# Split the last gate block of the final layer into two half-width passes, with its own norm and store path

A Trainium2 kernel in Tile, reviewed for correctness before it was run.

## The reference

~~~python
import jax, jax.numpy as jnp
from jax import lax
import numpy as np
D_MODEL = 1024
BATCH = 1
SEQ = 512
DEPTH = 2
N_MIXERS = 2
N_HEADS = 16
HEAD_DIM = D_MODEL // N_HEADS
Q_BLOCK = 128
CONV_WIDTH = 3
D_FF = 4 * D_MODEL
PLE_DIM = 256
N_ATTN = (DEPTH + 1) // 2
N_CONV = DEPTH // 2
RMS_EPS = 1e-6
NEG_INF = -1e30
kernel_name = "fox_shortconv_hybrid_trunk"
def rmsnorm(x, g):
    xf = x.astype(jnp.float32)
    y = xf * lax.rsqrt(jnp.mean(xf * xf, axis=-1, keepdims=True) + RMS_EPS)
    return (y * g.astype(jnp.float32)).astype(x.dtype)
def fox_attention(h, w_in, b_f, w_out):
    B, S, D = h.shape
    proj = h @ w_in
    q = proj[..., :D].reshape(B, S, N_HEADS, HEAD_DIM).transpose(0, 2, 1, 3)
    k = proj[..., D:2 * D].reshape(B, S, N_HEADS, HEAD_DIM).transpose(0, 2, 1, 3)
    v = proj[..., 2 * D:3 * D].reshape(B, S, N_HEADS, HEAD_DIM).transpose(0, 2, 1, 3)
    q = q * jnp.asarray(HEAD_DIM ** -0.5, q.dtype)
    f_logit = (proj[..., 3 * D:] + b_f).astype(jnp.float32)
    log_f = jax.nn.log_sigmoid(f_logit)
    c = lax.cumsum(log_f, axis=1).transpose(0, 2, 1)
    k_pos = jnp.arange(S)
    def q_block(i):
        start = i * Q_BLOCK
        qb = lax.dynamic_slice_in_dim(q, start, Q_BLOCK, axis=2)
        cb = lax.dynamic_slice_in_dim(c, start, Q_BLOCK, axis=2)
        s = jnp.einsum('bhqd,bhkd->bhqk', qb, k, preferred_element_type=jnp.float32)
        s = s + cb[..., :, None] - c[..., None, :]
        q_pos = start + jnp.arange(Q_BLOCK)
        s = jnp.where(k_pos[None, :] <= q_pos[:, None], s, NEG_INF)
        pr = jax.nn.softmax(s, axis=-1)
        return jnp.einsum('bhqk,bhkd->bhqd', pr.astype(v.dtype), v)
    o = lax.map(q_block, jnp.arange(S // Q_BLOCK))
    o = o.transpose(1, 0, 3, 2, 4).reshape(B, S, D)
    return o @ w_out
def short_conv(h, w_in, conv_w, w_out):
    D = h.shape[-1]
    proj = h @ w_in
    b_gate = proj[..., :D]
    c_gate = proj[..., D:2 * D]
    u = proj[..., 2 * D:]
    z = c_gate * u
    zc = lax.conv_general_dilated(
        z, conv_w[:, None, :].astype(z.dtype), window_strides=(1,),
        padding=[(CONV_WIDTH - 1, 0)],
        dimension_numbers=('NWC', 'WIO', 'NWC'),
        feature_group_count=D)
    return (b_gate * zc) @ w_out
def sq_relu_mlp(h, w_up, w_down):
    return jnp.square(jax.nn.relu(h @ w_up)) @ w_down
def setup_inputs(seed: int = 0) -> dict:
    key = jax.random.key(seed)
    ks = jax.random.split(key, 14)
    f32 = jnp.float32
    nrm = lambda k, shape, scale: jax.random.normal(k, shape, f32) * scale
    x = jax.random.normal(ks[0], (BATCH, SEQ, D_MODEL), f32)
    p = jax.random.normal(ks[1], (DEPTH, BATCH, SEQ, PLE_DIM), f32)
    norm_g = 1.0 + nrm(ks[2], (DEPTH, 6, D_MODEL), 0.05)
    w_attn_in = nrm(ks[3], (N_ATTN, D_MODEL, 3 * D_MODEL + N_HEADS), D_MODEL ** -0.5)
    b_forget = 2.0 + nrm(ks[4], (N_ATTN, N_HEADS), 0.5)
    w_attn_out = nrm(ks[5], (N_ATTN, D_MODEL, D_MODEL), D_MODEL ** -0.5)
    w_conv_in = nrm(ks[6], (N_CONV, D_MODEL, 3 * D_MODEL), D_MODEL ** -0.5)
    conv_w = nrm(ks[7], (N_CONV, CONV_WIDTH, D_MODEL), CONV_WIDTH ** -0.5)
    w_conv_out = nrm(ks[8], (N_CONV, D_MODEL, D_MODEL), D_MODEL ** -0.5)
    w_mlp_up = nrm(ks[9], (DEPTH, D_MODEL, D_FF), D_MODEL ** -0.5)
    w_mlp_down = nrm(ks[10], (DEPTH, D_FF, D_MODEL), D_FF ** -0.5)
    w_ple_proj = nrm(ks[11], (DEPTH, PLE_DIM, D_MODEL), PLE_DIM ** -0.5)
    w_ple_gate = nrm(ks[12], (DEPTH, D_MODEL, D_MODEL), D_MODEL ** -0.5)
    return {"x": x, "p": p, "norm_g": norm_g, "w_attn_in": w_attn_in,
            "b_forget": b_forget, "w_attn_out": w_attn_out, "w_conv_in": w_conv_in,
            "conv_w": conv_w, "w_conv_out": w_conv_out, "w_mlp_up": w_mlp_up,
            "w_mlp_down": w_mlp_down, "w_ple_proj": w_ple_proj, "w_ple_gate": w_ple_gate}
def reference(x, p, norm_g, w_attn_in, b_forget, w_attn_out, w_conv_in, conv_w,
              w_conv_out, w_mlp_up, w_mlp_down, w_ple_proj, w_ple_gate):
    for i in range(DEPTH):
        g = norm_g[i]
        hn = rmsnorm(x, g[0])
        j = i // N_MIXERS
        if i % N_MIXERS == 0:
            m = fox_attention(hn, w_attn_in[j], b_forget[j], w_attn_out[j])
        else:
            m = short_conv(hn, w_conv_in[j], conv_w[j], w_conv_out[j])
        x = x + rmsnorm(m, g[1])
        f = sq_relu_mlp(rmsnorm(x, g[2]), w_mlp_up[i], w_mlp_down[i])
        x = x + rmsnorm(f, g[3])
        gate = jax.nn.sigmoid(rmsnorm(x, g[4]) @ w_ple_gate[i])
        e = (p[i] @ w_ple_proj[i]) * gate
        x = x + rmsnorm(e, g[5])
    return x
_drawn_inputs = setup_inputs
def setup_inputs(seed=0):
    import zlib
    import numpy as np
    out = dict(_drawn_inputs(seed))
    spreads = {}
    factors = {}
    for name, (base, spread) in spreads.items():
        noise = np.random.default_rng([zlib.crc32(name.encode()), seed]).standard_normal(out[name].shape)
        drawn = base * np.exp(spread * noise) if base else spread * noise
        out[name] = __import__('jax').numpy.asarray(drawn.astype(out[name].dtype))
    for name, factor in factors.items():
        out[name] = (out[name] * factor).astype(out[name].dtype)
    return out
~~~

## The kernel before

This version passed the check below.

~~~python
from contextlib import ExitStack
import concourse.bass as bass
import concourse.tile as tile
from concourse import mybir
from concourse._compat import with_exitstack
from concourse.masks import make_identity
F32 = mybir.dt.float32
F32R = mybir.dt.float32r
AF = mybir.ActivationFunctionType
ALU = mybir.AluOpType
PSUM = bass.MemoryType.PSUM
DRAM = bass.MemoryType.DRAM
P = 128
D = 1024
S = 512
H = 16
HD = 64
FF = 4096
KT = D // P
NB = S // P
EPS = 1e-6
NEG = -1e30
PUT_OFF = 46000
LAG = 2
AHEAD = 2
STACK = 6
PAGES = 70
RAWS = 14
LEAD = 1
V_CHUNKS = ((768, 272), (0, 512), (512, 256))
SOON = 8
O_SOON = 1
FEW = 4
BLOCKS = ((0, 0), (1, 0), (0, 1), (1, 1), (2, 1), (3, 1), (2, 0), (3, 0))
EARLY = 4
BY_HAND = 2
SCORED = 12
LEFT = 10
LATE = 0
WARM = 16
PLE_OFF = 34000
PRODUCTS = {
    1: ("A11", "B11"), 2: ("A12", "B21"), 3: ("S4", "B22"), 4: ("A22", "T4"),
    5: ("S1", "T1"), 6: ("S2", "T2"), 7: ("S3", "T3"),
}
STEPS = (1, 2, 4, 5, 6, 7, 3)
class Pair:
    def __init__(self, hi, lo):
        self.hi, self.lo = hi, lo
    def at(self, view):
        return Pair(view(self.hi), view(self.lo))
@with_exitstack
def trunk(ctx: ExitStack, tc, g4T, x, xT, pT, g, g0T, wv, wqk, bf, wo, wci, cw, wco, wup, wdn, wpp, wpg, out):
    nc = tc.nc
    pool = lambda name, bufs, **k: ctx.enter_context(tc.tile_pool(name=name, bufs=bufs, **k))
    consts = pool("consts", 1)
    raws = pool("raws", RAWS)
    normed = pool("normed", 1)
    pages = pool("pages", PAGES)
    small = pool("small", 8)
    psum = pool("psum", 8, space=PSUM)
    dram = pool("dram", 1, space=DRAM)
    def page(name, dtype=F32):
        return pages.tile([P, S], dtype, tag="pg", name=name)
    def bank(name):
        return psum.tile([P, S], F32, tag="ps", name=name)
    def stat(name, n=1, dtype=F32):
        return small.tile([P, n], dtype, tag=f"st{n}", name=name, bufs=32 if n == 1 else 8)
    ident = consts.tile([P, P], F32, tag="ident", name="ident")
    make_identity(nc, ident)
    junk = consts.tile([P, S], F32, tag="junk", name="junk")
    neg_half = consts.tile([P, 1], F32, tag="neg_half", name="neg_half")
    nc.gpsimd.memset(neg_half, -0.5)
    g4_cols = []
    loads, order, where, ready, fetched, begun = [], [], {}, {}, [], [0]
    derived = {}
    def plan(key, src):
        where[key] = len(order)
        order.append((key, len(loads)))
        loads.append(src)
    def plan_down(l, gr):
        at = {}
        for name, r, c in (("B11", 0, 0), ("B21", 1, 0), ("B12", 0, 1), ("B22", 1, 1)):
            for p in range(2):
                at[name, p] = len(loads)
                loads.append(wdn[l, c, 4 * gr + 2 * p + r])
        for i in STEPS:
            name = PRODUCTS[i][1]
            for p in range(2):
                where["dn", l, gr, name, p] = len(order)
                order.append((("dn", l, gr, name, p), at if name[0] == "T" else at[name, p]))
        derived[l, gr] = at
    def fetch(upto):
        while len(fetched) < min(upto, len(loads)):
            n = len(fetched)
            raw = raws.tile([P, S], F32, tag="raw", name=f"raw{n}")
            fetched.append(raw)
            src = loads[n]
            nc.sync.dma_start(raw[:, : src.shape[-1]], src)
    def derive(l, gr):
        at = derived.pop((l, gr))
        fetch(max(at.values()) + 1)
        B = {key: fetched[n][:, :S] for key, n in at.items()}
        for p in range(2):
            for name, a, b in (("T1", "B12", "B11"), ("T3", "B22", "B12"), ("T2", "B22", "T1"),
                               ("T4", "B21", "T2")):
                t = page(f"{name}_{l}_{gr}_{p}")
                derived[l, gr, name, p] = t
                B[name, p] = t[:, :S]
                nc.gpsimd.tensor_tensor(out=B[name, p], in0=B[a, p], in1=B[b, p], op=ALU.subtract)
    def prepare(upto):
        while begun[0] < min(upto, len(order)):
            n = begun[0]
            begun[0] += 1
            key, at = order[n]
            if key[0] == "dn" and key[1:3] in derived:
                derive(*key[1:3])
            hi, lo = page(f"wh{n}", F32R), page(f"wl{n}", F32R)
            if isinstance(at, dict):
                raw, eng, w = derived.pop(key[1:]), nc.gpsimd, S
            else:
                fetch(at + 1)
                raw, eng, w = fetched[at], nc.vector, loads[at].shape[-1]
                fetched[at] = None
            if key[0] == "pg":
                c = g4_cols[key[1]][:, key[3] : key[3] + 1]
                nc.scalar.mul(hi[:, :w], raw[:, :w], c)
                nc.vector.scalar_tensor_tensor(
                    out=lo[:, :w], in0=raw[:, :w], scalar=c, in1=hi[:, :w].bitcast(F32),
                    op0=ALU.mult, op1=ALU.subtract,
                )
            else:
                split(hi[:, :w], lo[:, :w], raw[:, :w], eng)
            ready[key] = Pair(hi[:, :w], lo[:, :w])
    def wide(*key, soon=SOON):
        prepare(where[key] + 1 + soon)
        return ready[key]
    def narrow(*key, k, c, soon=SOON):
        c += k % 2 * 256
        return wide(*key, k // 2, soon=soon).at(lambda u: u[:, c : c + P])
    for l in range(2):
        if l == 0:
            for c, (_, width) in enumerate(V_CHUNKS):
                for k in range(KT * width // 512 if width < 272 else KT):
                    plan(("v", c, k), wv[c][k])
            for i in range(KT):
                for j in range(4):
                    plan(("qk", i, j), wqk[i, j])
            for k in range(KT):
                for n in range(2):
                    plan(("o", n, k), wo[n, k])
        else:
            for i in range(0, KT, 2):
                for s, key in enumerate((("cu", i), ("b", i), ("cu", i + 1))):
                    for j in range(4):
                        plan((*key, j), wci[3 * (i // 2) + s, j])
            for n in range(2):
                for k in range(KT):
                    plan(("co", n, k), wco[n, k])
        for gr in range(8):
            for i in range(2):
                for j in range(4):
                    plan(("up", l, 2 * gr + i, j), wup[l, 2 * gr + i, j])
            if gr < 7:
                plan_down(l, gr)
                continue
            for n in range(2):
                for f in range(4):
                    plan(("dn", l, gr, n, f), wdn[l, n, 4 * gr + f])
        for k in range(2):
            plan(("p", l, k), pT[l, :, k, :])
        for n in range(2):
            for k in range(2):
                plan(("pp", l, n, k), wpp[l, n, k])
        for n in range(2):
            for k in range(KT):
                plan(("pg", l, n, k), wpg[l, n, k])
    streamed, later = [0], []
    def put_off(key, work, columns=PUT_OFF):
        later.append((streamed[0] + columns, key, work))
    def due():
        while later and later[0][0] <= streamed[0]:
            later.pop(0)[2]()
    def need(*keys):
        while any(k in keys for _, k, _ in later):
            later.pop(0)[2]()
    def mm3(ps, a, b, start, stop):
        nc.tensor.matmul(ps, a.hi, b.hi, start=start, stop=False)
        nc.tensor.matmul(ps, a.hi, b.lo, start=False, stop=False)
        nc.tensor.matmul(ps, a.lo, b.hi, start=False, stop=stop)
        streamed[0] += 3 * ps.shape[-1]
        due()
    def split(hi, lo, src, eng=nc.vector):
        nc.scalar.copy(hi, src)
        eng.tensor_tensor(out=lo, in0=src, in1=hi.bitcast(F32), op=ALU.subtract)
    def split_by(hi, lo, src, by):
        nc.scalar.mul(hi, src, by)
        nc.vector.scalar_tensor_tensor(
            out=lo, in0=src, scalar=by, in1=hi.bitcast(F32), op0=ALU.mult, op1=ALU.subtract
        )
    def gain(l, i):
        ts = [page(f"g{l}_{i}_{n}") for n in range(2)]
        for n in range(2):
            nc.sync.dma_start(
                ts[n][:, :S],
                g[6 * l + i : 6 * l + i + 1, n * S : (n + 1) * S].partition_broadcast(P),
            )
        return ts
    def rstd(parts, name):
        v, y = stat(f"{name}_v"), stat(f"{name}_y")
        nc.gpsimd.tensor_scalar(
            out=v, in0=parts[0], scalar1=parts[1], scalar2=EPS, op0=ALU.add, op1=ALU.add
        )
        nc.gpsimd.tensor_tensor(out=y, in0=v, in1=neg_half, op=ALU.pow)
        return y
    def squares(src, name):
        ss = stat(name)
        nc.scalar.activation(junk, src, AF.Square, scale=D**-0.5, accum_out=ss)
        return ss
    def stats(t, xs, name):
        return rstd([squares(xs[n][:, :S], f"{name}_q{n}_{t}") for n in range(2)], f"{name}_r{t}")
    def scaled(t, n, xs, r, gB, name):
        h = page(f"{name}_h{t}_{n}")
        nc.vector.scalar_tensor_tensor(
            out=h[:, :S], in0=xs[n][:, :S], scalar=r, in1=gB[n][:, :S],
            op0=ALU.mult, op1=ALU.mult,
        )
        return h
    def turned(t, n, h, name):
        ps = bank(f"{name}_p{t}_{n}")
        for j in range(4):
            nc.tensor.transpose(ps[:, j * P : (j + 1) * P], h[:, j * P : (j + 1) * P], ident)
        return ps
    def keep(t, n, ps, hT):
        to = lambda h: h[:, 4 * n : 4 * n + 4, t * P : (t + 1) * P]
        split(to(hT.hi), to(hT.lo), ps.rearrange("p (j c) -> p j c", j=4))
    def pre_norm(t, xs, gB, hT, name):
        r = stats(t, xs, name)
        hs = [scaled(t, n, xs, r, gB, name) for n in range(2)]
        def turn():
            for n in range(2):
                keep(t, n, turned(t, n, hs[n], name), hT)
        put_off(t, turn)
    def turn_block(t, xs, hT, name, columns):
        def turn():
            for n in range(2):
                keep(t, n, turned(t, n, xs[n], name), hT)
        put_off(t, turn, columns)
    turned_x = Pair(
        *(normed.tile([P, KT, S], F32R, tag=f"hT{s}", name=f"hT{s}") for s in "hl")
    )
    def gained(m, gB, n, name, out=None):
        mg = page(name) if out is None else out
        nc.vector.tensor_tensor(out=mg[:, :S], in0=m, in1=gB[n][:, :S], op=ALU.mult)
        return mg
    def residual(t, mg, sums, xs, name):
        r = rstd(sums, f"{name}_r{t}")
        for n in range(2):
            nc.vector.scalar_tensor_tensor(
                out=xs[n][:, :S], in0=mg[n][:, :S], scalar=r, in1=xs[n][:, :S],
                op0=ALU.mult, op1=ALU.add,
            )
    def load_x(name, t):
        xs = [page(f"{name}{t}_{n}") for n in range(2)]
        for n in range(2):
            nc.sync.dma_start(xs[n][:, :S], x[t * P : (t + 1) * P, n * S : (n + 1) * S])
        return xs
    def tokens_of(pair, t):
        return pair.at(lambda h: h[:, t * P : (t + 1) * P])
    def tokens(pair, k, t):
        return pair.at(lambda h: h[:, k, t * P : (t + 1) * P])
    def soon(t, n):
        return FEW if n else SOON
    def mixer_out(kind, lhs, xs, gB, then, opened):
        mgs, sums = {}, {}
        for t, n in BLOCKS:
            if (t, n) == (2, 0):
                prepare(where[kind, 1, KT - 1] + 1 + SOON)
            at = (t, n) in opened
            ps = opened.pop((t, n)) if at else bank(f"{kind}{n}_{t}")
            for k in range(KT - 1 if at else 0, KT):
                mm3(ps, lhs(k, t), wide(kind, n, k, soon=soon(t, n)), k == 0, k == KT - 1)
            sums[t, n] = squares(ps, f"{kind}s{n}_{t}")
            mgs[t, n] = gained(ps, gB, n, f"{kind}m{n}_{t}")
            if (t, 1 - n) in mgs:
                residual(t, *([d.pop((t, i)) for i in range(2)] for d in (mgs, sums)), xs[t],
                         f"{kind}r")
                then(t)
    def attention(hT, first_xT, g0_col, first_x, by_hand):
        b_f = consts.tile([P, H], F32, tag="bf", name="b_f")
        vs = [[page(f"v{t}_{i}", F32R) for i in range(4)] for t in range(NB)]
        n_f = NB * H
        logit = stat("logit", n_f)
        lf = Pair(stat("lf_h", n_f, F32R), stat("lf_l", n_f, F32R))
        neg_c = dram.tile([NB, H, S], F32, tag="neg_c", name="neg_c")
        def logs():
            e, u, lg = stat("f_e", n_f), stat("f_u", n_f), stat("f_l", n_f)
            neg = stat("f_n", n_f)
            nc.vector.tensor_scalar(out=neg, in0=logit, scalar1=-1.0, scalar2=None, op0=ALU.mult)
            nc.vector.tensor_tensor(out=neg, in0=logit, in1=neg, op=ALU.min)
            nc.scalar.activation(e, neg, AF.Exp)
            nc.vector.tensor_scalar(out=u, in0=e, scalar1=1.0, scalar2=None, op0=ALU.add)
            nc.scalar.activation(lg, u, AF.Ln)
            rest, ru = stat("f_r", n_f), stat("f_ru", n_f)
            nc.vector.scalar_tensor_tensor(
                out=rest, in0=u, scalar=-1.0, in1=e, op0=ALU.add, op1=ALU.subtract
            )
            nc.vector.reciprocal(ru, u)
            nc.vector.tensor_tensor(out=rest, in0=rest, in1=ru, op=ALU.mult)
            nc.vector.tensor_tensor(out=lg, in0=lg, in1=rest, op=ALU.subtract)
            logf = stat("logf", n_f)
            nc.vector.scalar_tensor_tensor(
                out=logf, in0=logit, scalar=0.0, in1=lg, op0=ALU.min, op1=ALU.subtract
            )
            split(lf.hi, lf.lo, logf)
        def sums_of_logs(tri):
            ps_c = bank("ps_c")
            for b in range(NB):
                for half in (lf.hi, lf.lo):
                    nc.tensor.matmul(
                        ps_c[:H, b * P :], half[:, b * H : (b + 1) * H], tri[:, : S - b * P],
                        start=b == 0 and half is lf.hi, stop=b == NB - 1 and half is lf.lo,
                    )
            c_T = page("c_T")
            nc.vector.tensor_copy(c_T[:H, :S], ps_c[:H, :])
            for b in range(NB):
                n = (b + 1) * P
                t = page(f"neg_c{b}")
                nc.vector.tensor_scalar(
                    out=t[:H, :n], in0=c_T[:H, :n], scalar1=c_T[:H, b * P : b * P + 1],
                    scalar2=-1.0, op0=ALU.subtract, op1=ALU.mult,
                )
                nc.sync.dma_start(neg_c[b, :, :n], t[:H, :n])
        def keep_v(c, t, ps):
            c0, width = V_CHUNKS[c]
            n_v = min(width, D - c0)
            if n_v < width:
                nc.vector.scalar_tensor_tensor(
                    out=logit[:, t * H : (t + 1) * H], in0=ps[:, n_v:width], scalar=r0[t],
                    in1=b_f, op0=ALU.mult, op1=ALU.add,
                )
            for c1 in range(0, n_v, 256):
                src = ps[:, c1 : c1 + 256].rearrange("p (h d) -> p h d", d=HD)
                block = vs[t][(c0 + c1) // 256].rearrange("p (h r) -> p h r", r=P)
                split_by(block[:, :, :HD], block[:, :, HD:], src, r0[t])
        def values(c, t):
            ps = bank(f"v{c}_{t}")
            for k in range(KT):
                w = wide("v", c, k // 2).at(lambda u: u[:, k % 2 * 256 : k % 2 * 256 + 256])
                mm3(ps[:, :256], tokens(hT, k, t), w, k == 0, k == KT - 1)
            keep_v(c, t, ps)
        stacked, probs, outs, both = {}, {}, {}, {}
        def project(i):
            own = slice(0, HD), slice(HD, P)
            q = [page(f"q{e}_{i}", F32R) for e in range(2)]
            keys = [Pair(page(f"kh{e}_{i}", F32R), page(f"kl{e}_{i}", F32R)) for e in range(2)]
            for e in range(2):
                nc.gpsimd.memset(keys[e].lo[own[1 - e], :S].bitcast(F32), 0.0)
            for s in (1, 0):
                ps = bank(f"qk{i}_{s}")
                for k in range(KT):
                    mm3(
                        ps, narrow("qk", i, k=k, c=s * P),
                        hT.at(lambda h: h[:, k, :]), k == 0, k == KT - 1,
                    )
                    if k < KT - 1:
                        yield
                scaled_ps = page(f"qk{i}_{s}")[:, :S]
                nc.vector.tensor_tensor(out=scaled_ps, in0=ps, in1=r_row[:, :S], op=ALU.mult)
                ps = scaled_ps
                if s == 0:
                    for e in range(2):
                        hi, lo = q[e][own[e], :S], q[e][own[1 - e], :S]
                        nc.scalar.mul(hi, ps[own[e], :], HD**-0.5)
                        nc.vector.scalar_tensor_tensor(
                            out=lo, in0=ps[own[e], :], scalar=HD**-0.5, in1=hi.bitcast(F32),
                            op0=ALU.mult, op1=ALU.subtract,
                        )
                else:
                    for e in range(2):
                        split(keys[e].hi[own[e], :S], keys[e].lo[own[e], :S], ps[own[e], :])
                    for e in range(2):
                        nc.scalar.copy(keys[e].hi[own[1 - e], :S], ps[own[e], :])
                yield
            stacked[i] = q, keys
        def bias(h):
            i, e = h // 2, h % 2
            if e == 0:
                both[i] = page(f"pr{i}")
            long, rest = page(f"prl{h}"), page(f"prr{h}")
            probs[h] = [
                rest[:, 384:512], both[i][:, 256 * e : 256 * e + 256], rest[:, :384], long[:, :S],
            ]
            for b, pr in enumerate(probs[h]):
                n = (b + 1) * P
                nc.sync.dma_start(pr, neg_c[b, h : h + 1, :n].partition_broadcast(P))
                nc.gpsimd.affine_select(
                    out=pr[:, b * P : n], in_=pr[:, b * P : n], compare_op=ALU.is_ge,
                    fill=NEG, base=0, pattern=[[-1, P]], channel_multiplier=1,
                )
        def scores(i, b):
            n = (b + 1) * P
            nm = max(n, 256)
            heads = [(2 * i + e, bank(f"sc{2 * i + e}_{b}")) for e in range(2)]
            for (h, ps), at, key in zip(heads, *stacked[i]):
                for s, to in enumerate((key.hi, key.lo)):
                    nc.tensor.matmul(
                        ps[:, :nm], at[:, b * P : n], to[:, :nm], start=s == 0, stop=s == 1
                    )
            for h, ps in heads:
                pr = probs[h][b]
                nmx, sm, rs = (stat(f"{s}{h}_{b}") for s in ("nmx", "sm", "rs"))
                nc.vector.tensor_tensor_reduce(
                    out=pr, in0=ps[:, :n], in1=pr, scale=-1.0, scalar=3e38, op0=ALU.add,
                    op1=ALU.min, accum_out=nmx,
                )
                nc.scalar.activation(pr, pr, AF.Exp, bias=nmx, scale=-1.0, accum_out=sm)
                nc.vector.reciprocal(rs, sm)
                nc.gpsimd.tensor_scalar(out=pr, in0=pr, scalar1=rs, scalar2=None, op0=ALU.mult)
        weights, mixed = {}, {}
        def turn(h, j):
            ps = bank(f"pT{h}_{j}")
            for b in range(j, NB):
                nc.tensor.transpose(
                    ps[:, b * P : (b + 1) * P], probs[h][b][:, j * P : (j + 1) * P], ident
                )
            lo_q = min(j * P, S - 256)
            ph, pl = page(f"ph{h}_{j}", F32R), page(f"pl{h}_{j}", F32R)
            if lo_q < j * P:
                for z in (ph, pl):
                    nc.gpsimd.memset(z[:, lo_q : j * P].bitcast(F32), 0.0)
            split(ph[:, j * P : S], pl[:, j * P : S], ps[:, j * P :])
            weights[h, j] = (ph, pl)
        def mix(h, j):
            e = h % 2
            if j == 0:
                mixed[h] = bank(f"ps_o{h}")
                if e == 0:
                    outs[h // 2] = page(f"oT{h // 2}")
            ps_o = mixed[h]
            lo_q = min(j * P, S - 256)
            v = vs[j][h // 4][:, h % 4 * P : (h % 4 + 1) * P]
            ph, pl = weights.pop((h, j))
            nc.tensor.matmul(ps_o[:, lo_q:], v, ph[:, lo_q:S], start=j == 0, stop=False)
            nc.tensor.matmul(ps_o[:, lo_q:], v, pl[:, lo_q:S], start=False, stop=j == NB - 1)
            if j == NB - 1:
                a, b = slice(64 * e, 64 * e + 64), slice(64 - 64 * e, 128 - 64 * e)
                o2 = page(f"o2{h}")
                nc.scalar.copy(o2[a, :S], ps_o[b, :])
                nc.vector.tensor_tensor(
                    out=outs[h // 2][a, :S], in0=ps_o[a, :], in1=o2[a, :S], op=ALU.add
                )
                if e == 1:
                    complete.append(h // 2)
                    split_o()
        banks_o = {}
        oT, complete, streaming = [], [], [True]
        def split_o():
            if streaming:
                return
            if not oT:
                oT.append(turned_x)
            while complete:
                k = complete.pop(0)
                split(oT[0].hi[:, k, :], oT[0].lo[:, k, :], outs.pop(k)[:, :S])
        def out_part(ts, ks):
            streaming.clear()
            split_o()
            for k in ks:
                for t in ts:
                    for n in range(2):
                        if (t, n) not in banks_o:
                            banks_o[t, n] = bank(f"o{n}_{t}")
                        w = wide("o", n, k, soon=O_SOON)
                        mm3(banks_o[t, n], tokens(oT[0], k, t), w, k == 0, False)
                        yield
        def stream():
            for i in range(1, KT):
                yield from project(i)
            yield from out_part((0,), range(6))
            yield from out_part((1,), range(6))
            prepare(where["o", 1, KT - 1] + 1)
            yield from out_part((0, 1), (6,))
        nc.sync.dma_start(b_f, bf[0:1, :].partition_broadcast(P))
        E = mybir.EngineType
        r0 = {}
        r_row, every = page("r_row"), page("every")
        nc.gpsimd.memset(every[:, :P], 1.0)
        def chunk(c, after):
            width = V_CHUNKS[c][1]
            banks = [bank(f"v{c}_{t}") for t in range(NB)]
            for k in range(KT):
                if c == 0:
                    split_by(hT.hi[:, k, :], hT.lo[:, k, :], first_xT[k][:, :S], g0_col[:, k : k + 1])
                w = wide("v", c, k, soon=0)
                for t in range(NB):
                    mm3(banks[t][:, :width], tokens(hT, k, t), w, k == 0, k == KT - 1)
                after(k)
            return banks
        with tc.manual_schedule(engines={E.PE, E.DVE, E.Activation}):
            banks = {0: chunk(0, lambda k: None)}
            def between(k):
                t = k - 1
                if 0 <= t < NB:
                    r0[t] = stats(t, first_x[t], "n0")
                    nc.gpsimd.tensor_scalar(
                        out=every[:, (t + 1) * P : (t + 2) * P] if t < NB - 1 else diag[:, :P],
                        in0=ident, scalar1=r0[t], scalar2=None, op0=ALU.mult,
                    )
                if k >= NB:
                    keep_v(0, k - NB, banks[0][k - NB])
                    prepare(where["v", 2, 0] + 1 + k - NB)
            diag = page("diag")
            banks[1] = chunk(1, between)
            prepare(where["qk", 0, 0] + 2)
            spread = bank("r_row")
            for t in range(NB):
                nc.tensor.matmul(
                    spread[:, t * P : (t + 1) * P], every[:, :P],
                    every[:, (t + 1) * P : (t + 2) * P] if t < NB - 1 else diag[:, :P],
                    start=True, stop=True,
                )
            for t in range(NB):
                keep_v(1, t, banks[1][t])
            nc.scalar.copy(r_row[:, :S], spread)
        tri = page("tri", F32R)
        ones = page("ones")
        nc.gpsimd.memset(ones[:, :S], 1.0)
        nc.gpsimd.affine_select(
            out=ones[:, :S], in_=ones[:, :S], compare_op=ALU.is_ge, fill=0.0, base=0,
            pattern=[[1, S]], channel_multiplier=-1,
        )
        nc.vector.tensor_copy(tri[:, :S], ones[:, :S])
        logs()
        for t in range(NB):
            values(2, t)
            if t == 1:
                sums_of_logs(tri)
        bias(0)
        bias(1)
        for _ in project(0):
            pass
        main = stream()
        for _ in range(8):
            next(main)
        n_sc, done = 4 * H, 8
        for c in range(-SCORED, n_sc + LAG):
            if c == n_sc - BY_HAND:
                by_hand.enter_context(tc.manual_schedule(engines={E.PE}))
            last = n_sc - SCORED - 8
            share = (
                2 * (c + SCORED + 1) if c < last
                else 112 + (c - last + 1) * (28 - LEFT) // (SCORED + 7 + LAG)
            )
            while done < max(share + AHEAD, min(share + STACK, 112)):
                next(main, None)
                done += 1
            if 0 <= c < n_sc:
                turn(c // 4, c % 4)
            if c >= LAG:
                mix((c - LAG) // 4, (c - LAG) % 4)
            if c % 2 == 0 and c + SCORED < n_sc:
                scores((c + SCORED) // 8, (c + SCORED) % 8 // 2)
            for h in range(2, H):
                if c == 8 * (h // 2) - SCORED - (7 if h % 2 == 0 else 4):
                    bias(h)
        for _ in main:
            pass
        return oT[0], banks_o
    def conv(hT):
        taps = consts.tile([P, KT, 3], F32, tag="taps", name="taps")
        nc.sync.dma_start(taps, cw)
        ys = []
        def project(key, s, name, lo, hi):
            need(*range(lo // P, hi // P))
            ps = bank(name)
            for k in range(KT):
                mm3(
                    ps[:, : hi - lo], narrow(*key, k=k, c=s * P),
                    hT.at(lambda h: h[:, k, lo:hi]), k == 0, k == KT - 1,
                )
            return ps
        def gates(i, z, lo, hi):
            n = hi - lo
            c = project(("cu", i), 0, f"c{i}_{lo}", lo, hi)
            u = project(("cu", i), 1, f"u{i}_{lo}", lo, hi)
            cs = page(f"cs{i}_{lo}")
            nc.scalar.copy(cs[:, :n], c[:, :n])
            nc.vector.tensor_tensor(
                out=z[:, lo:hi], in0=u[:, :n], in1=cs[:, :n], op=ALU.mult
            )
        def finish(i, z, y, lo, hi):
            n = hi - lo
            b = project(("b", i - i % 2), i % 2, f"b{i}_{lo}", lo, hi)
            a = page(f"za{i}_{lo}")
            nc.scalar.mul(a[:, :n], z[:, lo:hi], taps[:, i, 2:3])
            for w in (1, 0):
                c = max(2 - w - lo, 0)
                nc.vector.scalar_tensor_tensor(
                    out=a[:, c:n], in0=z[:, lo + c + w - 2 : hi + w - 2],
                    scalar=taps[:, i, w : w + 1], in1=a[:, c:n], op0=ALU.mult, op1=ALU.add,
                )
            nc.vector.tensor_tensor(out=a[:, :n], in0=b[:, :n], in1=a[:, :n], op=ALU.mult)
            split(y.hi[:, lo:hi], y.lo[:, lo:hi], a[:, :n])
        for i0 in range(0, KT, 2):
            zs, both = [], []
            for i in (i0, i0 + 1):
                zs.append(page(f"z{i}"))
                both.append(Pair(page(f"yh{i}", F32R), page(f"yl{i}", F32R)))
            for lo, hi in ((0, 256), (256, 512)) if i0 == 0 else ((0, 512),):
                gates(i0, zs[0], lo, hi)
                finish(i0, zs[0], both[0], lo, hi)
                gates(i0 + 1, zs[1], lo, hi)
                need(*range(NB))
                finish(i0 + 1, zs[1], both[1], lo, hi)
            ys += both
        return lambda k, t: tokens_of(ys[k], t)
    def mlp(l, hT, xs, then, late):
        acc = {}
        def square(out, r):
            nc.scalar.activation(out, r, AF.Square)
        def up(gr, done, soon=lambda f: SOON):
            for lo, hi in ((0, 256), (256, 512)) if gr == 0 else ((0, 512),):
                n = hi - lo
                for f in range(4):
                    need(*range(lo // P, hi // P), *(range(NB) if f == 3 else ()))
                    ps = bank(f"up{l}_{gr}_{f}_{lo}")
                    for k in range(KT):
                        mm3(
                            ps[:, :n], narrow("up", l, 2 * gr + f // 2, k=k, c=f % 2 * P, soon=soon(f)),
                            hT.at(lambda h: h[:, k, lo:hi]), k == 0, k == KT - 1,
                        )
                    r = page(f"r{l}_{gr}_{f}_{lo}")
                    nc.scalar.activation(r[:, :n], ps[:, :n], AF.Relu)
                    done(f, lo, hi, r)
        def halves(gr, f, names, src, A):
            w = S // 2 * len(names)
            part = Pair(*(page(f"{names[0]}{s}{l}_{gr}_{f}", F32R) for s in "hl"))
            split(part.hi[:, :w], part.lo[:, :w], src[:, :w])
            for name, c in zip(names, (slice(0, S // 2), slice(S // 2, S))):
                A[name, f // 2] = part.at(lambda h: h[:, c])
        def quarters(gr, f, q, s, A):
            L, R = slice(0, S // 2), slice(S // 2, S)
            sums = lambda out, a, b, op: nc.gpsimd.tensor_tensor(out=out, in0=a, in1=b, op=op)
            if f % 2 == 0:
                s[f] = page(f"s34{l}_{gr}_{f}")
                sums(s[f][:, L], q[f][:, L], q[f][:, R], ALU.subtract)
                return
            left, right = q[f - 1], q[f]
            halves(gr, f, ("A12", "A22"), right, A)
            s12, s34 = page(f"s12{l}_{gr}_{f}"), s[f - 1]
            sums(s12[:, L], left[:, R], right[:, R], ALU.add)
            sums(s12[:, R], s12[:, L], left[:, L], ALU.subtract)
            sums(s34[:, R], right[:, L], s12[:, R], ALU.subtract)
            halves(gr, f, ("S1", "S2"), s12, A)
            halves(gr, f, ("S3", "S4"), s34, A)
        def down(gr, A):
            for i in STEPS:
                a_name, b_name = PRODUCTS[i]
                banks = [bank(f"dn{l}_{gr}_{i}{s}") for s in range(2)]
                for p in range(2):
                    w = wide("dn", l, gr, b_name, p)
                    for s in range(2):
                        mm3(
                            banks[s], A[a_name, p].at(lambda h: h[:, s * P : (s + 1) * P]), w,
                            p == 0, p == 1,
                        )
                for s in range(2):
                    if gr == 0:
                        acc[i, s] = page(f"acc{l}_{i}_{s}")
                        nc.scalar.copy(acc[i, s][:, :S], banks[s])
                    else:
                        a = acc[i, s][:, :S]
                        nc.vector.tensor_tensor(out=a, in0=banks[s], in1=a, op=ALU.add)
        def combine():
            for s in range(2):
                for to, i in ((2, 1), (6, 1), (7, 6), (4, 7), (6, 5), (3, 6), (5, 7)):
                    a = acc[to, s][:, :S]
                    nc.gpsimd.tensor_tensor(out=a, in0=a, in1=acc[i, s][:, :S], op=ALU.add)
            return {
                (2 * half + s, n): acc[i, s]
                for s in range(2) for i, half, n in ((2, 0, 0), (3, 0, 1), (4, 1, 0), (5, 1, 1))
            }
        for gr in range(7):
            A, s, q = {}, {}, {f: page(f"q{l}_{gr}_{f}") for f in range(4)}
            def done(f, lo, hi, r):
                square(q[f][:, lo:hi], r[:, : hi - lo])
                if lo == 0 and f % 2 == 0:
                    halves(gr, f, ("A11",), q[f], A)
                if hi == S:
                    quarters(gr, f, q, s, A)
            up(gr, done)
            down(gr, A)
        total, hs, gB = combine(), [], []
        def done(f, lo, hi, r):
            h = Pair(*(page(f"h{s}{l}_{f}", F32R) for s in "hl"))
            nc.scalar.activation(h.hi[:, :S], r[:, :S], AF.Square)
            sq = page(f"q{l}_{f}")
            square(sq[:, :S], r[:, :S])
            nc.vector.tensor_tensor(
                out=h.lo[:, :S], in0=sq[:, :S], in1=h.hi[:, :S].bitcast(F32), op=ALU.subtract
            )
            hs.append(h)
            if f == LATE:
                gB.extend(late())
        up(7, done, lambda f: SOON + 2 * f)
        for t in range(NB):
            banks = [bank(f"dn{l}_7_{t}_{n}") for n in range(2)]
            for f, n in [(f, n) for f in range(4) for n in range(2)] if t == 0 else [
                (f, n) for n in range(2) for f in range(4)
            ]:
                w = wide("dn", l, 7, n, f, soon=14)
                mm3(banks[n], tokens_of(hs[f], t), w, f == 0, f == 3)
            for n in range(2):
                a = total[t, n][:, :S]
                nc.vector.tensor_tensor(out=a, in0=banks[n], in1=a, op=ALU.add)
            fs = [total[t, n][:, :S] for n in range(2)]
            sums = [squares(f, f"fs{l}_{t}_{n}") for n, f in enumerate(fs)]
            mg = [gained(f, gB, n, None, total[t, n]) for n, f in enumerate(fs)]
            residual(t, mg, sums, xs[t], f"mr{l}")
            then(t)
    def ple(l, hT, xs, rs, gB, then):
        def proj(t, n):
            pe = bank(f"pp{l}_{n}_{t}")
            for k in range(2):
                mm3(
                    pe, tokens_of(wide("p", l, k), t),
                    wide("pp", l, n, k), k == 0, k == 1,
                )
            return pe
        early = [proj(t, n) for t, n in BLOCKS[:EARLY]]
        mgs, sums = {}, {}
        for t, n in BLOCKS:
            need(t)
            if (t, n) == (2, 0):
                prepare(where["pg", l, 1, KT - 1] + 1 + SOON)
            pe = early.pop(0) if early else None
            if pe is None and l == 1 and (t, n) == BLOCKS[-1]:
                pe = proj(t, n)
            ps = bank(f"pg{l}_{n}_{t}")
            for k in range(KT):
                w = wide("pg", l, n, k, soon=soon(t, n))
                mm3(ps, tokens(hT, k, t), w, k == 0, k == KT - 1)
            gate = page(f"gate{l}_{n}_{t}")
            nc.scalar.activation(gate[:, :S], ps, AF.Sigmoid, scale=rs[t])
            pe = pe or proj(t, n)
            e = page(f"e{l}_{n}_{t}")
            nc.vector.tensor_tensor(out=e[:, :S], in0=pe, in1=gate[:, :S], op=ALU.mult)
            sums[t, n] = squares(e[:, :S], f"es{l}_{n}_{t}")
            mgs[t, n] = gained(e[:, :S], gB, n, f"em{l}_{n}_{t}")
            if (t, 1 - n) in mgs:
                residual(t, *([d.pop((t, i)) for i in range(2)] for d in (mgs, sums)), xs[t],
                         f"er{l}")
                then(t)
    g0_col = consts.tile([P, KT], F32, tag="g0_col", name="g0_col")
    warm = page("warm")
    nc.vector.memset(warm[:, :S], 0.0)
    first_xT = [page(f"xT{k}") for k in range(KT)]
    with tc.manual_schedule(engines={mybir.EngineType.SP, mybir.EngineType.Activation}):
        nc.scalar.dma_start(g0_col, g0T)
        for k in range(KT):
            (nc.scalar if k < 2 else nc.sync).dma_start(first_xT[k][:, :S], xT[k])
            fetch(k + 1)
        first_x = []
        for t in range(NB):
            fetch(KT + t + 1)
            first_x.append(load_x("xc", t))
    idle = bank("idle")
    for _ in range(WARM):
        nc.tensor.matmul(idle[:, :P], warm[:, :P], warm[:, :P], start=True, stop=True)
    kept = dram.tile([2, NB, 2, P, S], F32, tag="kept", name="kept")
    hT = turned_x
    by_hand = ExitStack()
    lhs, opened = attention(hT, first_xT, g0_col, first_x, by_hand)
    oT = lhs
    lhs = lambda k, t: tokens(oT, k, t)
    kind = "o"
    xs = [load_x("xb", t) for t in range(NB)]
    for l in range(2):
        if l == 1:
            lhs, kind, opened = conv(hT), "co", {}
        g1, g2 = gain(l, 1), gain(l, 2)
        hT = turned_x
        mixer_out(
            kind, lhs, xs, g1, lambda t: pre_norm(t, xs[t], g2, hT, f"n2{l}"), opened
        )
        by_hand.close()
        h2 = hT
        hT = turned_x
        rs = {}
        for t in range(NB):
            for n in range(2):
                nc.sync.dma_start(kept[l, t, n], xs[t][n][:, :S])
        def late():
            for t in range(NB):
                for n in range(2):
                    xs[t][n] = page(f"xd{l}_{t}_{n}")
                    nc.sync.dma_start(xs[t][n][:, :S], kept[l, t, n])
            g3 = gain(l, 3)
            g4_cols.append(consts.tile([P, KT], F32, tag=f"g4_{l}", name=f"g4_{l}"))
            nc.sync.dma_start(g4_cols[l], g4T[l])
            return g3
        def summed(t):
            turn_block(t, xs[t], hT, f"n4{l}", PLE_OFF)
            rs[t] = stats(t, xs[t], f"n4{l}")
        mlp(l, h2, xs, summed, late)
        h4 = hT
        g5 = gain(l, 5)
        if l == 0:
            g0 = gain(1, 0)
            hT = turned_x
            then = lambda t: pre_norm(t, xs[t], g0, hT, "n0b")
        else:
            def then(t):
                for n in range(2):
                    nc.sync.dma_start(
                        out[t * P : (t + 1) * P, n * S : (n + 1) * S], xs[t][n][:, :S]
                    )
        ple(l, h4, xs, rs, g5, then)
def layout(x, p, norm_g, w_attn_in, b_forget, w_attn_out, w_conv_in, conv_w, w_conv_out,
           w_mlp_up, w_mlp_down, w_ple_proj, w_ple_gate):
    import numpy as np
    def tiles(w, k, c):
        K, C = w.shape
        t = w.reshape(K // (P * k), k, P, C // c, c).transpose(3, 0, 2, 1, 4)
        return t.reshape(C // c, K // (P * k), P, k * c)
    wa = np.asarray(w_attn_in)[0]
    g4T = np.asarray(norm_g)[:, 4].reshape(2, KT, P).transpose(0, 2, 1)
    got = {"x": np.asarray(x)[0], "g": np.asarray(norm_g).reshape(12, D)}
    got["pT"] = np.asarray(p)[:, 0].reshape(2, S, 2, P).transpose(0, 3, 2, 1)
    for c, (c0, w) in enumerate(V_CHUNKS):
        got[f"wv{c}"] = tiles(wa[:, 2 * D + c0 : 2 * D + c0 + w], 2 if w == 256 else 1, w)[0]
    qk = np.concatenate(
        [wa[:, :D].reshape(D, KT, P), wa[:, D : 2 * D].reshape(D, KT, P)], axis=2
    ).reshape(D, 2 * D)
    got["wqk"] = tiles(qk, 2, 256)
    got["bf"] = np.asarray(b_forget)
    got["xT"] = got["x"].reshape(S, KT, P).transpose(1, 2, 0)
    got["g0T"] = np.asarray(norm_g)[0, 0].reshape(KT, P).T
    got["g4T"] = g4T
    got["wo"] = tiles(np.asarray(w_attn_out)[0], 1, S)
    b, c, u = (np.asarray(w_conv_in)[0].reshape(D, 3, KT // 2, 2, P)[:, s] for s in range(3))
    ci = np.stack([c[:, :, 0], u[:, :, 0], b[:, :, 0], b[:, :, 1], c[:, :, 1], u[:, :, 1]], axis=2)
    got["wci"] = tiles(ci.reshape(D, 3 * D), 2, 256)
    got["cw"] = np.asarray(conv_w)[0].reshape(3, KT, P).transpose(2, 1, 0)
    got["wco"] = tiles(np.asarray(w_conv_out)[0], 1, S)
    up, dn = np.asarray(w_mlp_up), np.asarray(w_mlp_down)
    got["wup"] = np.stack([tiles(up[l], 2, 256) for l in range(2)])
    got["wdn"] = np.stack([tiles(dn[l], 1, S) for l in range(2)])
    got["wpp"] = np.stack([tiles(np.asarray(w_ple_proj)[l], 1, S) for l in range(2)])
    got["wpg"] = np.stack([tiles(np.asarray(w_ple_gate)[l], 1, S) for l in range(2)])
    return {k: np.ascontiguousarray(v) for k, v in got.items()}
def kernel(**inputs):
    import concourse.bacc as bacc
    from concourse.bass_utils import run_bass_kernel_spmd
    arrays = layout(**inputs)
    nc = bacc.Bacc("TRN2", target_bir_lowering=False, num_devices=1)
    aps = {
        n: nc.dram_tensor(f"in_{n}", a.shape, mybir.dt.from_np(a.dtype), kind="ExternalInput").ap()
        for n, a in arrays.items()
    }
    aps["wv"] = [aps.pop(f"wv{c}") for c in range(3)]
    out = nc.dram_tensor("out_0", (S, D), F32, kind="ExternalOutput").ap()
    with tile.TileContext(nc, schedule_with_timeline_sim=True) as tc:
        trunk(tc, **aps, out=out)
    r = run_bass_kernel_spmd(nc, [{f"in_{n}": a for n, a in arrays.items()}], core_ids=[0])
    return r.results[0]["out_0"].reshape(1, S, D)
~~~

## The change

The final block of the second layer's gated embedding step has no later work to hide behind, so the change shortens its serial tail. The new `last` computes the gate product in two halves of 256 columns. The first half's sigmoid, product and squares can then run under the second half's matmuls, and the last sum of squares is seeded with everything already known, leaving only the power to do. The two residual halves are stored as they finish, one from the sync queue and one from the scalar queue.

~~~diff
--- before.py
+++ after.py
@@ -206,17 +206,20 @@
                 g[6 * l + i : 6 * l + i + 1, n * S : (n + 1) * S].partition_broadcast(P),
             )
         return ts
     def rstd(parts, name):
-        v, y = stat(f"{name}_v"), stat(f"{name}_y")
+        v = stat(f"{name}_v")
         nc.gpsimd.tensor_scalar(
             out=v, in0=parts[0], scalar1=parts[1], scalar2=EPS, op0=ALU.add, op1=ALU.add
         )
+        return inverse_root(v, name)
+    def inverse_root(v, name):
+        y = stat(f"{name}_y")
         nc.gpsimd.tensor_tensor(out=y, in0=v, in1=neg_half, op=ALU.pow)
         return y
-    def squares(src, name):
+    def squares(src, name, to=junk):
         ss = stat(name)
-        nc.scalar.activation(junk, src, AF.Square, scale=D**-0.5, accum_out=ss)
+        nc.scalar.activation(to, src, AF.Square, scale=D**-0.5, accum_out=ss)
         return ss
     def stats(t, xs, name):
         return rstd([squares(xs[n][:, :S], f"{name}_q{n}_{t}") for n in range(2)], f"{name}_r{t}")
     def scaled(t, n, xs, r, gB, name):
@@ -727,17 +730,48 @@
                     pe, tokens_of(wide("p", l, k), t),
                     wide("pp", l, n, k), k == 0, k == 1,
                 )
             return pe
+        def last(t, n, other, before):
+            pe = proj(t, n)
+            gate, e, mg, sq = (page(f"{s}_last") for s in ("gate", "e", "em", "es"))
+            cut = [slice(c, c + S // 2) for c in (0, S // 2)]
+            v0, v = stat("last_e"), stat("last_v")
+            for c in cut:
+                ps = bank(f"pg{l}_{n}_{t}_{c.start}")[:, : S // 2]
+                for k in range(KT):
+                    w = wide("pg", l, n, k, soon=0).at(lambda u: u[:, c])
+                    mm3(ps, tokens(hT, k, t), w, k == 0, k == KT - 1)
+                nc.scalar.activation(gate[:, c], ps, AF.Sigmoid, scale=rs[t])
+                nc.vector.tensor_tensor(out=e[:, c], in0=pe[:, c], in1=gate[:, c], op=ALU.mult)
+                if c.start == 0:
+                    q = squares(e[:, c], "last_q", junk[:, c])
+                    nc.gpsimd.tensor_scalar(
+                        out=v0, in0=before, scalar1=q, scalar2=EPS, op0=ALU.add, op1=ALU.add
+                    )
+                else:
+                    nc.vector.tensor_tensor_reduce(
+                        out=sq[:, c], in0=e[:, c], in1=e[:, c], scale=1.0 / D, scalar=v0,
+                        op0=ALU.mult, op1=ALU.add, accum_out=v,
+                    )
+                nc.vector.tensor_tensor(out=mg[:, c], in0=e[:, c], in1=gB[n][:, c], op=ALU.mult)
+            r = inverse_root(v, "last")
+            for m, at, q in ((other, 1 - n, nc.sync), (mg, n, nc.scalar)):
+                to = xs[t][at][:, :S]
+                nc.vector.scalar_tensor_tensor(
+                    out=to, in0=m[:, :S], scalar=r, in1=to, op0=ALU.mult, op1=ALU.add
+                )
+                then(t, at, q)
         early = [proj(t, n) for t, n in BLOCKS[:EARLY]]
         mgs, sums = {}, {}
         for t, n in BLOCKS:
             need(t)
             if (t, n) == (2, 0):
                 prepare(where["pg", l, 1, KT - 1] + 1 + SOON)
             pe = early.pop(0) if early else None
-            if pe is None and l == 1 and (t, n) == BLOCKS[-1]:
-                pe = proj(t, n)
+            if l == 1 and (t, n) == BLOCKS[-1]:
+                last(t, n, mgs[t, 1 - n], sums[t, 1 - n])
+                break
             ps = bank(f"pg{l}_{n}_{t}")
             for k in range(KT):
                 w = wide("pg", l, n, k, soon=soon(t, n))
                 mm3(ps, tokens(hT, k, t), w, k == 0, k == KT - 1)
@@ -810,11 +844,11 @@
             g0 = gain(1, 0)
             hT = turned_x
             then = lambda t: pre_norm(t, xs[t], g0, hT, "n0b")
         else:
-            def then(t):
-                for n in range(2):
-                    nc.sync.dma_start(
+            def then(t, only=None, queue=nc.sync):
+                for n in range(2) if only is None else (only,):
+                    queue.dma_start(
                         out[t * P : (t + 1) * P, n * S : (n + 1) * S], xs[t][n][:, :S]
                     )
         ple(l, h4, xs, rs, g5, then)
 def layout(x, p, norm_g, w_attn_in, b_forget, w_attn_out, w_conv_in, conv_w, w_conv_out,
~~~

## The check

The check is the build for the chip, then a run in the instruction-level simulator with its race detector on. The run must end, and the outputs must be finite and agree with the reference within bounds. The ways it can end:

A. it passes
B. a data race: two accesses to the same memory (SBUF, PSUM or DRAM) that nothing orders, a PSUM bank conflict among them
C. a semaphore race: a wait that different increments can meet, or an increment or clear that is not ordered with a wait and can change what the wait sees
D. deadlock or hang: instructions wait on each other for ever, whether the build finds the cycle, the simulator stops, or the run times out
E. NaN or inf turns up in an output or on the way
F. wrong values: finite, but they differ from the reference by more than the check allows
G. a read of memory that was never written or still holds another tile's data, or an access out of bounds
H. the build refuses the kernel: no space, an operand or instruction that the hardware rules do not allow, or a check of the builder such as low-precision accumulation
I. the chip stops the program with an error

## The review, before the run

**Least trusted place: the seeded reduction.** `tensor_tensor_reduce(... scale=1.0 / D, scalar=v0, op0=ALU.mult, op1=ALU.add, accum_out=v)` is a new form. The version that passed calls it only with `scalar=3e38` and `op1=ALU.min`.
- If the builder takes only a number here, the build stops.
- The old call shows that `scale` does not touch the seed, since a seed of -3e38 would ruin the minimum. It does not show whether the seed enters once or per element, because 3e38 is neutral for `min` either way. A per-element seed would add `v0` 256 times and give wrong rows.
- The operand is `[P, 1]` fp32, the form that `scalar_tensor_tensor` already takes as `scalar=r`. Per the Trainium skill's VectorE page on scalar operands, a scalar may be an immediate or a per-partition operand. A reduction seeded once, from a per-partition value, is the natural reading.

**Norm arithmetic.**
- `BLOCKS[-1]` is (3, 0), so `before` is the finished sum for (3, 1), already scaled by 1/D.
- `v0 = before + q + EPS`, where `q` covers columns 0 to 255 with `scale=D**-0.5`.
- The reduction adds columns 256 to 511 times 1/D. That covers all 1024 columns, with EPS once. `inverse_root` raises the result to -0.5, as `rstd` did.

**Helper edits.**
- `squares(..., to=junk)` binds `junk` after it is created, and old callers are unchanged.
- `rstd` issues the same two GpSimd instructions as before.

**PSUM.**
- `pe` takes one bank and each half of the gate product takes its own `bank(...)[:, : S // 2]`, so three of eight slots.
- Each half opens with `k == 0` and closes with `k == KT - 1` in a separate bank, so neither start flag clears the other's bits.
- Only the 256 written columns are read. `pe[:, c]` is the only PSUM input of its VectorE multiply.
- Tile orders the ScalarE and VectorE reads after the matmuls.

**Weights.**
- `wide("pg", l, n, k, soon=0)` asks for n = 0 weights prepared for the earlier n = 0 blocks and still held, because this block is their last reader.
- `.at(lambda u: u[:, c])` is evaluated at once, so the loop variable is not captured late.
- 256 columns of a float32r operand is a width already used in `gates`.

**Pages.** Four pages (`gate`, `e`, `em`, `es`) replace three.
- Live at that point are about 16 for the n = 0 gate weights, 8 for `p` and the n = 0 `pp` pairs, at most 8 for `xs`, 2 for the gain and 1 for `other`.
- That is about 35 of 70 with no later weight stream, so no slot cycle. `st1` has 32 slots and gains only a handful of short-lived tiles.

**Uninitialised reads.**
- `gate`, `e` and `mg` are written in both halves before `m[:, :S]` reads the full row.
- `sq` is written only in the second half and never read.
- `v` is first written by the reduction and read only by the power.

**Cross-engine order.**
- VectorE writes `e[:, 0:256]`, ScalarE squares it, GpSimd forms `v0`, VectorE reads it, GpSimd takes the power, and VectorE applies `r`. Every step is a tile dependency that Tile turns into a wait.
- No manual schedule is active here, since `by_hand.close()` has run.

**Output.**
- The pairs `(other, 1 - n, nc.sync)` and `(mg, n, nc.scalar)` match `xs[3][1]` and `xs[3][0]`.
- `then(t, at, q)` stores one half each to disjoint columns. The scalar queue already issues DMAs at the start of the kernel.
- `break` leaves nothing undone, because this is the final block. Layer 0 never enters `last`, so its one-argument `then` is safe.

**Deferred work.** `need(t)` runs before the branch, so `hT` for token block 3 is complete. `later` holds nothing that `mm3` could trigger wrongly.

Chances: A 0.80, B 0.02, C 0.01, D 0.02, E 0.01, F 0.04, G 0.01, H 0.08, I 0.01.
Forecast: A.

## The result

The version passed the check.

## An earlier try

An earlier version of this change was refused by the build:

~~~text
ValueError: I-13382: Engine Pool is invalid for TensorScalarPtr instruction. Must be DVE. A scalar_tensor_tensor runs only on the Vector engine (DVE), and the compiler refuses the program. Use nc.vector.scalar_tensor_tensor
  line 903, in kernel: trunk(tc, **aps, out=out)
  line 857, in trunk: ple(l, h4, xs, rs, g5, then)
  line 776, in ple: last(t, n, mgs[t, 1 - n], sums[t, 1 - n])
  line 764, in last: eng.scalar_tensor_tensor(
~~~

From that version to this one:

~~~diff
--- before.py
+++ after.py
@@ -755,16 +755,12 @@
                     )
                 nc.vector.tensor_tensor(out=mg[:, c], in0=e[:, c], in1=gB[n][:, c], op=ALU.mult)
             r = inverse_root(v, "last")
-            a, b = cut
-            for eng, m, at, c, q in (
-                (nc.gpsimd, mg, n, a, nc.sync), (nc.vector, other, 1 - n, slice(0, S), nc.sync),
-                (nc.vector, mg, n, b, nc.scalar),
-            ):
-                to = xs[t][at][:, c]
-                eng.scalar_tensor_tensor(
-                    out=to, in0=m[:, c], scalar=r, in1=to, op0=ALU.mult, op1=ALU.add
-                )
-                then(t, at, c, q)
+            for m, at, q in ((other, 1 - n, nc.sync), (mg, n, nc.scalar)):
+                to = xs[t][at][:, :S]
+                nc.vector.scalar_tensor_tensor(
+                    out=to, in0=m[:, :S], scalar=r, in1=to, op0=ALU.mult, op1=ALU.add
+                )
+                then(t, at, q)
         early = [proj(t, n) for t, n in BLOCKS[:EARLY]]
         mgs, sums = {}, {}
         for t, n in BLOCKS:
@@ -849,10 +845,10 @@
             hT = turned_x
             then = lambda t: pre_norm(t, xs[t], g0, hT, "n0b")
         else:
-            def then(t, n=None, c=slice(0, S), q=nc.sync):
-                for n in range(2) if n is None else (n,):
-                    q.dma_start(
-                        out[t * P : (t + 1) * P, n * S + c.start : n * S + c.stop], xs[t][n][:, c]
+            def then(t, only=None, queue=nc.sync):
+                for n in range(2) if only is None else (only,):
+                    queue.dma_start(
+                        out[t * P : (t + 1) * P, n * S : (n + 1) * S], xs[t][n][:, :S]
                     )
         ple(l, h4, xs, rs, g5, then)
 def layout(x, p, norm_g, w_attn_in, b_forget, w_attn_out, w_conv_in, conv_w, w_conv_out,
~~~

## Why

**Engine of the residual step.** The earlier try decides this one. Its loop began with `(nc.gpsimd, mg, n, a, nc.sync)` and called `eng.scalar_tensor_tensor(`, and the build answered "Engine Pool is invalid for TensorScalarPtr instruction. Must be DVE." The first trip is the only one that names `nc.gpsimd`, so that trip was refused. The version that passes writes `nc.vector.scalar_tensor_tensor(` on both trips. It also drops the column split of `mg` and changes the arguments of `then`, but the message concerns the engine alone.

GpSimd still serves this tail through `nc.gpsimd.tensor_scalar(` for `v0` and `nc.gpsimd.tensor_tensor(out=y, in0=v, in1=neg_half, op=ALU.pow)`. `rstd` already issued both forms, on SBUF operands, in the version before the change.

**Seeded reduction.** `scalar=v0` had no precedent in this kernel, whose other call passes 3e38 with `min`. The earlier try already held this call ahead of the refused line, and tracing got past it. The passing run then shows that the whole build takes it.

The values say how the seed enters.
- `v0` holds the sum for columns 512 to 1023, the sum for columns 0 to 255, and `EPS`.
- The reduction adds columns 256 to 511 with `scale=1.0 / D`.
- A seed counted at each of 256 elements would make `v` more than 190 times too large, and `r` some 14 times too small.
- A seed that was ignored would leave about a quarter of the sum, and `r` about twice too large.

Either would spoil rows 384 to 511. Agreement with the reference therefore points to one entry of the seed. The bounds of the check are not shown, so this is an inference, though the errors would be large. Adding `EPS` in the reduction again would be a slip too small to argue from this result.

**PSUM groups.** Each half gets its own `bank(f"pg{l}_{n}_{t}_{c.start}")[:, : S // 2]`. With `pe`, the block needs three of eight slots. Putting both halves in one bank would also be sound if they ran one after the other, but then the second half's matmuls would share a bank with the first half's sigmoid read and would have to wait for it, which gives up part of the overlap. That layout was not run.

**Weights read by halves.** The n = 0 gate weights were planned before the n = 1 weights, and `prepare(where["pg", l, 1, KT - 1] + 1 + SOON)` has run at block (2, 0). `soon=0` therefore prepares nothing new. The pages stay held because this block still reads them.

**Both halves complete before the whole is read.** `gate[:, c]`, `e[:, c]` and `mg[:, c]` are written for both members of `cut`, and only then does the residual read `m[:, :S]`. `sq` stays half unwritten and nobody reads it. Reading `sq[:, :S]` anywhere would have met bytes that this tile never wrote; this was not run.

**Leaving the loop.** `break` skips the ordinary residual and `then(t)`, but `last` does both, with one store per half: `xs[3][1]` on `nc.sync` and `xs[3][0]` on `nc.scalar`. They cover different columns of `out`. Tile makes each store wait for the vector write of its half.

**Not settled.** The result says nothing about whether the tail became shorter. No run leaves out one piece of the change, so the places other than the engine choice rest on reading plus one pass.

## On a chip

The Trainium skill's VectorE page says that a Vector instruction may read the tail of its predecessor's output stale when no semaphore stands between them, so the reduction over `e[:, c]`, right behind the multiply that writes it, relies on a chip on the wait that Tile emits there; in the page's measurement one Vector instruction between the two, or strict ordering, also removed the fault. Whether the change saves time on a chip rests on nothing shown.

## The review in hindsight

The forecast was right. The deciding step was the norm arithmetic: "That covers all 1024 columns, with EPS once." Together with the completeness of `mg` before the full-row read, it closed the value faults that the code alone can settle.

The place of least trust was also well chosen, since no earlier call in this kernel seeds a reduction from a tile. The review did not close it from the code, and said so with "is the natural reading". The passing values now support that reading.

One point is left unsaid. The review follows the chain with "VectorE applies `r`", which is right for this version, but does not ask which engines may run that instruction. The earlier try failed on exactly that point. The kernel's own usage gives a hint of where the line runs, though not a proof: every `scalar_tensor_tensor` in it is on `nc.vector`, while GpSimd is given `tensor_tensor`, `tensor_scalar`, `memset` and `affine_select`.

## What to carry to other kernels

When a change moves an elementwise step to another engine to shorten a tail, check that the very instruction is allowed there: the build refuses `scalar_tensor_tensor` on GpSimd, although `tensor_tensor` and `tensor_scalar` run there. When a reduction is seeded with a partial sum, list the columns that each term covers and count the epsilon once. When a block is cut into halves, check that every tile read at full width has been written in both halves.
